# A change to a kernel

A Trainium2 kernel in raw Bass. Each change is traced through the code before it is run; then its result is given, and at the end why.

## The inputs

From the reference program:

~~~python
D_MODEL = 2048
BATCH = 1
SEQ = 256
DEPTH = 1
MIX_WIDTH = D_MODEL
ATT_HEADS = 8
ATT_HEAD_DIM = (MIX_WIDTH // 2) // ATT_HEADS
ATT_WIDTH = ATT_HEADS * ATT_HEAD_DIM
DILATED_CONFIGS = ((128, 1), (512, 4), (2048, 16))
RET_HEADS = 8
RET_V_DIM = (MIX_WIDTH - ATT_WIDTH) // RET_HEADS
RET_K_DIM = RET_V_DIM // 2
RET_QK_WIDTH = RET_HEADS * RET_K_DIM
RET_WIDTH = RET_HEADS * RET_V_DIM
RET_CHUNK = 128
IN_WIDTHS = (ATT_WIDTH, ATT_WIDTH, ATT_WIDTH, RET_QK_WIDTH, RET_QK_WIDTH, RET_WIDTH, RET_WIDTH)
IN_WIDTH = sum(IN_WIDTHS)
IN_SPLITS = tuple(int(i) for i in np.cumsum(IN_WIDTHS)[:-1])
D_FF = ((8 * D_MODEL // 3 + 255) // 256) * 256
N_ADA = 9
EPS = 1e-6
kernel_name = 'hybrid_dilated_attn_retention_macaron_adaln'
_drawn_inputs = setup_inputs
def setup_inputs(seed: int = 0) -> dict:
    key = jax.random.key(seed)
    ks = jax.random.split(key, 16)
    D = D_MODEL
    f32 = jnp.float32
    def nrm(k, shape, scale):
        return jax.random.normal(k, shape, f32) * scale
    def gain(k):
        return 1.0 + 0.01 * jax.random.normal(k, (DEPTH, D), f32)
    return {
        'x': jax.random.normal(ks[0], (BATCH, SEQ, D), f32),
        'c': jax.random.normal(ks[1], (BATCH, D), f32),
        'w_ada': nrm(ks[2], (DEPTH, D, N_ADA * D), 0.5 * D ** -0.5),
        'b_ada': nrm(ks[3], (DEPTH, N_ADA * D), 0.01),
        'g_ffn1': gain(ks[4]),
        'w1_gate': nrm(ks[5], (DEPTH, D, D_FF), D ** -0.5),
        'w1_up': nrm(ks[6], (DEPTH, D, D_FF), D ** -0.5),
        'w1_down': nrm(ks[7], (DEPTH, D_FF, D), D_FF ** -0.5),
        'g_mix': gain(ks[8]),
        'w_in': nrm(ks[9], (DEPTH, D, IN_WIDTH), D ** -0.5),
        'w_out': nrm(ks[10], (DEPTH, MIX_WIDTH, D), MIX_WIDTH ** -0.5),
        'g_ffn2': gain(ks[11]),
        'w2_gate': nrm(ks[12], (DEPTH, D, D_FF), D ** -0.5),
        'w2_up': nrm(ks[13], (DEPTH, D, D_FF), D ** -0.5),
        'w2_down': nrm(ks[14], (DEPTH, D_FF, D), D_FF ** -0.5),
        'g_final': 1.0 + 0.01 * jax.random.normal(ks[15], (D,), f32),
    }
def setup_inputs(seed=0):
    import zlib
    import numpy as np
    out = dict(_drawn_inputs(seed))
    spreads = {}
    factors = {'b_ada': 5.944, 'g_ffn1': 8.0, 'g_mix': 8.0, 'g_ffn2': 8.0, 'g_final': 5.49}
    for name, (base, spread) in spreads.items():
        noise = np.random.default_rng([zlib.crc32(name.encode()), seed]).standard_normal(out[name].shape)
        drawn = base * np.exp(spread * noise) if base else spread * noise
        out[name] = __import__('jax').numpy.asarray(drawn.astype(out[name].dtype))
    for name, factor in factors.items():
        out[name] = (out[name] * factor).astype(out[name].dtype)
    return out
~~~

## The kernel

This version passes the check below. Parts that the changes do not touch are left out, as marked.

~~~python
from contextlib import ExitStack
import numpy as np
import concourse.bass as bass
import concourse.mybir as mybir
F32 = mybir.dt.float32
F32R = mybir.dt.float32r
BF16 = mybir.dt.bfloat16
ALU = mybir.AluOpType
ACT = mybir.ActivationFunctionType
AX = mybir.AxisListType
P = 128
T = 256
D = 2048
DT = D // P
FF = 5632
GW = 512
NT = GW // P
KC = 2
CH = KC * GW
RING = 4
HEADS = 8
DK = 64
MIX_IN = 6144
# ... lines 24 to 28 left out
FA = 6
EARLY = 4
LATE = 2
SLICES = DT // KC
FIRST = 4
PART = 4
GATES = (2, 5, 8)
AQ, AK, AV, RQ, RK, RV, RG = 0, 8, 16, 24, 28, 32, 40
class Group:
    def __init__(self, kind, n, side, chunks, ahead=None, tile0=0, column=0):
        self.kind, self.n, self.side, self.chunks, self.count = kind, n, side, list(chunks), len(chunks)
        self.first, self.last = self.chunks[0], self.chunks[-1]
        self.ahead, self.tile0, self.column = ahead, tile0, column
GATE, UP, DOWN, IN, OUT = "gate", "up", "down", "in", "out"
def plan():
    groups, held, at = [], {}, 0
    numbers = {GATE: 0, UP: 0, DOWN: 0, IN: 0, OUT: 0}
    def add(kind, side, count, first, tile0=0, column=0, chunks=None):
# ... lines 47 to 53 left out
    at = 2 * FIRST * SLICES
# ... lines 55 to 57 left out
    for f in range(2):
        for first, bodies in ((FIRST if f == 0 else 0, FA), (FA, BODIES)):
# ... lines 60 to 63 left out
            tiles = (bodies - (0 if bodies == FA else FA)) * NT
# ... lines 65 to 67 left out
        if f == 0:
# ... lines 69 to 73 left out
            for q in range(4):
                add(OUT, q % 2, SLICES, at, column=q)
                at += SLICES
            marks["ffn2"] = at
    marks["end"] = at
    return groups, marks
GROUPS, MARKS = plan()
WHOLE, PARTED, LATER = GROUPS[:FIRST], GROUPS[FIRST:2 * FIRST], GROUPS[2 * FIRST:]
OPEN_END = 2 * FIRST * SLICES
ADA_FROM = FIRST * (PART + SLICES) - RING
# ... lines 84 to 90 stand in the diff
ADA_ORDER = ([16 * v + k for s in range(SLICES) for v in (1, 0) for k in (2 * s, 2 * s + 1)]
             + [16 * v + k for v in (2, 4, 3, 5, 7, 6, 8) for k in range(DT)])
ADA_PACE = ((ADA_FROM, 0), (MARKS["in"] - 8, 82), (MARKS["in"] + 6, 82), (MARKS["in"] + 33, 91),
            (MARKS["out"], 91), (MARKS["out"] + 20, 96), (MARKS["ffn2"] + 10, 96), (MARKS["ffn2"] + 78, 112))
def ada_chunks():
    at = []
    for (c0, n0), (c1, n1) in zip(ADA_PACE, ADA_PACE[1:]):
        at += [c0 + (c1 - c0) * (i + 1) // (n1 - n0) - 1 for i in range(n1 - n0)]
    return at
ADA_AT = ada_chunks()
ADA_EARLY = SLICES * 4
def vector_done(v):
    return ADA_AT[max(i for i, m in enumerate(ADA_ORDER) if m // DT == v) - ADA_EARLY]
def schedule():
    table = {}
    def put(chunk, *stages):
        table.setdefault(chunk, []).extend(stages)
    def boundary(n, res):
        c0 = NORM_AT[n] - TAIL + 1
        put(c0 - 10, ("warm_root", n))
# ... lines 111 to 128 stand in the diff
        put(vector_done(v) + 1, ("gate_col", layer))
    for n in (1, 2):
        put(NORM_AT[n] - 4, ("mod_scale", n))
    res = 0
    for g in GROUPS:
        e = g.last
        if g.kind == GATE:
# ... lines 136 to 166 left out
    for i, c in enumerate(ROT_AT):
# ... lines 168 to 170 left out
    for h in range(HEADS):
        put(RET_FROM + 2 * h, ("ret_scores", h))
        put(RET_FROM + 2 * h + 1, ("ret_out", h))
        put(RET_FROM + 2 * h + 2, ("stats", h))
# ... lines 175 to 181 stand in the diff
        put(RET_FROM + 20 + p, ("split_ret", p))
    for h in range(4, 8):
# ... lines 184 to 191 stand in the diff
    extra = {NORM_AT[n] + 1 + i: RING + i for n in (1, 2) for i in range(2)}
    slot, before, user, turn = [], [], {}, 0
    for c in range(CHUNKS):
        if c in extra:
            at = extra[c]
        else:
            at, turn = turn % RING, turn + 1
        slot.append(at)
        before.append(user.get(at))
        user[at] = c
# ... lines 202 to 208 stand in the diff
        i = 4 * s
        order += [("ada", i), ("ada", i + 1), ("ada", i + 2), ("w", i), ("w", i + 1), ("ada", i + 3), ("scale", s),
                  ("w", i + 2), ("low", s), ("w", i + 3)]
    i, start, end = 4 * PART, FIRST * PART, ADA_FROM
    pending = None
    for c in range(start, end):
        order.append(("w", c))
# ... lines 216 to 230 left out
def tables():
# ... lines 232 to 234 left out
    at = np.arange(T, dtype=np.float32).reshape(2, P).T[:, :, None]
# ... lines 236 to 239 left out
    count = sum(((dist >= 0) & (dist <= window) & (dist % dilation == 0)).astype(float)
# ... lines 241 to 246 left out
    return np.concatenate([part[n] for n, _ in TABLE], 1).astype(np.float32)
def build(nc, x_in, c_in, w_ada, b_ada, gains_in, g_final, w_all, table_in_hbm, out_t):
    with ExitStack() as ctx:
        def sb(name, shape, dt=F32):
            return ctx.enter_context(nc.sbuf_tensor(name, shape, dt))
# ... lines 252 to 262 stand in the diff
        s3 = sb("scratch3", [P, 2 * GW])
        tab = sb("table", [P, table_in_hbm.shape[1]])
        ada = sb("ada", [P, 9 * DT])
        gain = sb("gains", [P, 3, DT])
        scl = sb("mod_scale", [P, DT])
        c_col = sb("cond_col", [P, DT])
        c_row = sb("cond_row", [P, D])
        gate_row = sb("gate_row", [P, D])
        gate_col = sb("gate_col", [P, DT])
        ssq = sb("sum_squares", [P, 2, 4])
        total = sb("total_squares", [P, 2])
        part = sb("part_mean", [P, 2])
        warm = sb("warm", [P, 4])
        root = sb("root", [P, 2])
        rinv = sb("inverse_root", [P, 2])
        var = sb("var", [P, 3, 2 * HEADS])
        mv = sb("mean_var", [P, 2 * HEADS, 2])
        stats = sb("stats", [P, 2, 6])
        mx = sb("score_max", [P, 2, 2])
# ... lines 282 to 300 stand in the diff
            tb[name] = tab[:, at:at + n]
            at += n
        ident, eps, cos, sin = tb["ident"], tb["eps"], tb["cos"], tb["sin"]
        mask, count = tb["mask"], tb["count"]
        junk = s0[:, :].bitcast(BF16)
# ... lines 306 to 309 left out
        c_turned = sem("c_turned")
# ... lines 311 to 314 left out
        x_in_sem = [sem(f"x_in{t}") for t in range(2)]
        raw_in = [sem(f"raw_in{i}") for i in range(RING)]
        early_in = [sem(f"early_in{i}") for i in range(EARLY)]
        ada_in = [sem(f"ada_in{i}") for i in range(LATE)]
        c_ready = sem("c_ready")
# ... lines 320 to 328 left out
        hid_turned = sem("hid_turned")
        hid_hi = sem("hid_hi")
        hid_ready = sem("hid_ready")
        in_kept = sem("in_kept")
# ... lines 333 to 339 stand in the diff
        mod_hi = sem("mod_hi")
        gained = sem("gained")
        root_ready = sem("root_ready")
        scl_ready = sem("scl_ready")
        xn_ready = sem("xn_ready")
        xt_done = sem("xt_done")
        xt_kept = sem("xt_kept")
        mod_f32 = sem("mod_f32")
        mod_ready = sem("mod_ready")
# ... lines 349 to 385 left out
        def aside(g):
            at = (g.n - PARTED[0].n) * 2 * GW
# ... lines 388 to 395 left out
        def both(buf):
            return buf.rearrange("p (b n) -> p b n", b=2)
        def scaled(q):
            return (s1, s2)[q % 2]
# ... lines 400 to 411 stand in the diff
            hi, lo = (AQ + k, AK + k) if k < HEADS else (RV + k - HEADS, RG + k - HEADS)
            return proj_r[:, hi, :], proj_r[:, lo, :]
        def y_pair(p):
            return proj_r[:, RV + 2 * p:RV + 2 * p + 2, :], proj_r[:, RG + 2 * p:RG + 2 * p + 2, :]
# ... lines 416 to 425 left out
        def _(sp):
            def w_chunk(c):
                if c >= RING:
                    sp.wait_ge(lo_ready, c - RING + 1)
                sp.dma_start(raw[:, c % RING, :], w_all[c]).then_inc(raw_in[c % RING], 16)
            def early_tile(i):
                if i >= EARLY:
                    sp.wait_ge(ada_step, i - EARLY + 1)
                sp.dma_start(ada_early[:, i % EARLY, :], w_ada[i]).then_inc(early_in[i % EARLY], 16)
            def late_tile(i):
                if i - ADA_EARLY >= LATE:
                    sp.wait_ge(ada_step, i - LATE + 1)
                sp.dma_start(araw[:, i % LATE, :], w_ada[i]).then_inc(ada_in[i % LATE], 16)
            def gate_store(layer):
                sp.wait_ge(gate_ready, layer + 1)
                sp.dma_start(gate_hbm[layer].rearrange("(p j) -> p j", j=DT), gate_col[:, :]).then_inc(gate_out, 16)
            def gate_load(layer):
                sp.wait_ge(gate_out, 16 * layer + 16)
                if layer == 0:
                    sp.wait_ge(hid_turned, FIRST)
                else:
                    sp.wait_ge(res_free, (8, 12)[layer - 1])
# ... lines 448 to 458 stand in the diff
            for kind, n in OPENING:
                if kind == "ada" and n >= EARLY:
                    early_tile(n)
                elif kind == "w" and n >= RING:
                    w_chunk(n)
            late = {}
            for i in range(len(ADA_AT) - LATE):
                at = ADA_AT[i] + 8
                for n in (1, 2):
                    if ADA_AT[i] < NORM_AT[n] < ADA_AT[i + LATE]:
                        at = NORM_AT[n] + 12
# ... lines 470 to 475 left out
            for c in range(ADA_FROM, CHUNKS):
                w_chunk(c)
                for i in late.get(c, ()):
                    if c - 12 in (NORM_AT[1], NORM_AT[2]):
                        sp.wait_ge(w_free, c - 12 + 3)
# ... lines 481 to 485 left out
                if c == OPEN_END + 16:
                    sp.wait_ge(hid_f32, FIRST)
                    sp.dma_start(tab[:, EARLY_COLS:], table_in_hbm[:, EARLY_COLS:]).then_inc(table_in, 16)
                if c == CHUNKS - 60:
                    sp.wait_ge(ada_step, 9 * DT)
                    sp.dma_start(c_row[:, :], g_final.to_broadcast([P, D])).then_inc(final_in, 16)
            half = 2 * GW
            for t in range(2):
                sp.wait_ge(out_act, t + 1)
                sp.dma_start(out_t[:, t, 0:half], xs[:, t, 0:half]).then_inc(out_stored, 16)
                sp.wait_ge(out_dve, t + 1)
                sp.dma_start(out_t[:, t, half:], xs[:, t, half:]).then_inc(out_stored, 16)
            sp.wait_ge(out_stored, 64)
        @block.scalar
        def _(act):
            def w_hi(c):
                act.wait_ge(raw_in[c % RING], 16 * (c // RING + 1))
                if BEFORE[c] is not None:
                    act.wait_ge(w_free, BEFORE[c] + 1)
                if SLOT[c] >= RING:
                    act.wait_ge(ada_step, ada_done(c))
                nc.scalar.copy(w_parts(c)[0], raw[:, c % RING, :]).then_inc(hi_ready, 1)
            def set_group_aside(g):
                act.wait_ge(w_free, g.chunks[PART - 1] + 1)
                nc.scalar.copy(both(aside(g)), ps[:, 2 * g.side:2 * g.side + 2, :]).then_inc(set_aside, 1)
            def silu(b):
# ... lines 512 to 516 left out
                act.wait_ge(w_free, g.last + 1)
                if b >= FIRST:
                    act.wait_ge(hid_turned, b - 1)
                nc.scalar.activation(both(hid_buf(b)[:, :]), ps[:, 2 * g.side:2 * g.side + 2, :], ACT.Silu).then_inc(silu_ready, 1)
            def hid_high(b):
                act.wait_ge(hid_turned, b + 1)
                nc.scalar.copy(hid[:, hid_tiles(b), 0:T], by_tile(hid_bank(b), NT)).then_inc(hid_hi, 1)
            def in_keep(i):
                g = IN_GROUPS[i]
                act.wait_ge(w_free, g.last + 1)
                for t in range(2):
                    ins = nc.scalar.copy(proj[:, g.tile0:g.tile0 + NT, t * P:t * P + P],
                                         ps[:, 2 * g.side + t, :].rearrange("p (n i) -> p n i", i=P))
# ... lines 530 to 536 stand in the diff
                                               accum_out=ssq[:, t, q:q + 1])
                ins.then_inc(sq_ready, 1)
            def tail_squares(m):
                n, t = m // 2, m % 2
                act.wait_ge(res_step, 2 * (RES_AT[n] + 3) + t + 1)
                nc.scalar.activation(s2[:, t * GW:t * GW + GW], xs[:, t, 3 * GW:], ACT.Square,
                                     accum_out=ssq[:, t, 3:4]).then_inc(sq_ready, 1)
            def warm_root(n):
                nc.scalar.activation(warm[:, n:n + 1], eps[:, 0:1], ACT.Sqrt)
# ... lines 546 to 552 stand in the diff
                if q >= 2:
                    act.wait_ge(xt_done, 2 * (q - 2) + 2)
                for t in range(2):
                    ins = nc.scalar.activation(xn_buf(t, q), xs[:, t, GW * q:GW * q + GW], ACT.Copy, scale=rinv[:, t:t + 1])
                ins.then_inc(xn_ready, 1)
            def keep_x(j):
                act.wait_ge(xt_done, j + 1)
                nc.scalar.copy(xnt[:, 2 * j:2 * j + 2, :], by_tile(j, 2)).then_inc(xt_kept, 1)
            def modulate_first(j):
                act.wait_ge(const_in, 32)
                act.wait_ge(scl_ready, j + 1)
                act.wait_ge(xt_kept, j + 1)
                if j >= 2:
                    act.wait_ge(mod_ready, j - 1)
                for t, k in enumerate((2 * j, 2 * j + 1)):
                    ins = nc.scalar.activation(plain(j)[:, t * T:t * T + T], xnt[:, k, :], ACT.Identity, scale=scl[:, k:k + 1],
                                               bias=ada[:, k:k + 1])
                ins.then_inc(mod_f32, 1)
# ... lines 571 to 583 stand in the diff
                act.wait_ge(rinv_ready, 6 + t)
                act.wait_ge(gained, 2)
                nc.scalar.activation(xs[:, t, 0:2 * GW], xs[:, t, 0:2 * GW], ACT.Copy, scale=rinv[:, t:t + 1]).then_inc(out_act, 1)
            def keep_qk(n):
                act.wait_ge(qk_turned, n + 1)
                nc.scalar.copy(turned_pair(n), ps[:, 7, :].rearrange("p (n t) -> p n t", t=T)).then_inc(qk_kept, 1)
# ... lines 590 to 594 left out
            def keep_p(h):
# ... lines 596 to 598 left out
                nc.scalar.copy(att_buf(s1, h), ps[:, 5, 0:3 * P]).then_inc(pt_kept, 1)
            def att_hi(h):
                act.wait_ge(ao_done, h + 1)
                nc.scalar.copy(y_split(h)[0], ps[:, 6, 0:T]).then_inc(y_hi, 1)
            def keep_o(h):
                act.wait_ge(ro_done, h + 1)
                nc.scalar.copy(proj[:, RV + h, :], ps[:, 5, 0:T]).then_inc(ro_kept, 1)
            def std(half):
                act.wait_ge(var_ready, half + 1)
                c = slice(HEADS * half, HEADS * half + HEADS)
                nc.scalar.activation(var[:, 2, c], var[:, 1, c], ACT.Sqrt).then_inc(std_ready, 1)
            def silu_g(half):
                act.wait_ge(in_kept, len(IN_GROUPS) - 1 + half)
                g = proj[:, RG + 4 * half:RG + 4 * half + 4, :]
                nc.scalar.activation(g, g, ACT.Silu).then_inc(g_silu, 1)
            def ret_hi(p):
                act.wait_ge(y_turned, p + 1)
                nc.scalar.copy(y_pair(p)[0], by_tile(y_bank(p), 2)).then_inc(y_hi, 1)
            stage = {"silu": silu, "turn_hid": hid_high, "in_keep": in_keep, "squares": squares, "root": take_root,
                     "tail_squares": tail_squares, "warm_root": warm_root, "final": final, "mod": modulate, "turn_qk": keep_qk, "exp": exp, "turn_p": keep_p, "split_att": att_hi,
                     "ret_out": keep_o, "std": std, "silu_g": silu_g, "split_ret": ret_hi}
            act.wait_ge(c_in_sem, 16)
# ... lines 621 to 651 stand in the diff
                if kind == "scale" and n > 0:
                    pending = n
                elif kind == "w" and n >= FIRST:
                    w_hi(n)
                    if pending is not None:
                        modulate_first(pending)
# ... lines 658 to 667 left out
        def _(dve):
# ... lines 669 to 673 left out
            def w_lo(c):
                dve.wait_ge(hi_ready, c + 1)
                hi, lo = w_parts(c)
                nc.vector.tensor_tensor(lo, raw[:, c % RING, :], hi.bitcast(F32), ALU.subtract).then_inc(lo_ready, 1)
            def ada_tile(i):
                if i < ADA_EARLY:
                    dve.wait_ge(early_in[i % EARLY], 16 * (i // EARLY + 1))
                    src = ada_early[:, i % EARLY, :]
                else:
                    dve.wait_ge(ada_in[i % LATE], 16 * ((i - ADA_EARLY) // LATE + 1))
# ... lines 684 to 687 left out
                nc.vector.tensor_tensor_reduce(junk, src, c_row[:, :], 1.0, ada[:, m:m + 1], ALU.mult, ALU.add,
                                               ada[:, m:m + 1]).then_inc(ada_step, 1)
            def set_gate(layer):
                v = GATES[layer]
                dve.wait_ge(ada_step, max(i for i, m in enumerate(ADA_ORDER) if m // DT == v) + 1)
                if layer > 0:
                    dve.wait_ge(gate_out, 16 * layer)
                nc.vector.tensor_scalar(gate_col[:, :], ada[:, v * DT:v * DT + DT], (0.5, 1.0, 0.5)[layer], None,
                                        ALU.mult).then_inc(gate_ready, 1)
            def mod_scale(n, tiles=slice(0, DT), done=None):
                v = 3 * n + 1
                dve.wait_ge(ada_step, max(i for i, m in enumerate(ADA_ORDER) if m // DT in (v, v - 1)) + 1 if n else done)
                nc.vector.scalar_tensor_tensor(out=scl[:, tiles], in0=ada[:, v * DT + tiles.start:v * DT + tiles.stop], scalar=1.0,
                                               in1=gain[:, n, tiles], op0=ALU.add, op1=ALU.mult).then_inc(scl_ready, 1)
            def gate_sum(b):
                g = group(GATE, b)
                dve.wait_ge(w_free, g.last + 1)
                nc.vector.tensor_tensor(both(aside(g)), ps[:, 2 * g.side:2 * g.side + 2, :], both(aside(g)),
                                        ALU.add).then_inc(gate_summed, 1)
            def product(b):
                g, gate = group(UP, b), hid_source(b)
                dve.wait_ge(w_free, g.last + 1)
# ... lines 710 to 714 left out
                nc.vector.tensor_tensor(both(gate), both(gate), up, ALU.mult).then_inc(hid_f32, 1)
            def hid_low(b):
                dve.wait_ge(hid_hi, b + 1)
                tiles = hid_tiles(b)
                nc.vector.tensor_tensor(hid[:, tiles, T:2 * T], by_tile(hid_bank(b), NT), hid[:, tiles, 0:T].bitcast(F32),
                                        ALU.subtract).then_inc(hid_ready, 1)
            def residual(r):
                g = RES_GROUPS[r]
                cols = slice(GW * g.column, GW * g.column + GW)
                dve.wait_ge(w_free, g.last + 1)
# ... lines 725 to 732 left out
                for t in range(2):
                    nc.vector.tensor_tensor(xs[:, t, cols], xs[:, t, cols], s1[:, t * GW:t * GW + GW],
                                            ALU.add).then_inc(res_step, 1)
            def tail_residual(m):
# ... lines 737 to 741 left out
                else:
                    dve.wait_ge(w_free, g.last + 1)
                dve.wait_ge(res_step, 2 * r + t)
                part_sum = s1[:, t * GW:t * GW + GW]
                ins = nc.vector.tensor_tensor(part_sum, ps[:, 2 * g.side + t, :], gate_row[:, cols], ALU.mult)
                if t == 0:
                    then(ins)
                else:
                    ins.then_inc(res_free, 1)
# ... lines 751 to 757 stand in the diff
                n, t = m // 2, m % 2
                dve.wait_ge(root_ready, 2 * n + t)
                ins = nc.vector.reciprocal(rinv[:, t:t + 1], root[:, t:t + 1])
# ... lines 761 to 767 stand in the diff
                    ins = nc.vector.tensor_tensor(xs[:, t, cols], xs[:, t, cols], c_row[:, cols], ALU.mult)
                ins.then_inc(gained, 1)
            def final(t):
                if t == 0:
                    dve.wait_ge(gained, 3)
                x = xs[:, t, 3 * GW:]
                nc.vector.scalar_tensor_tensor(out=x, in0=x, scalar=rinv[:, t:t + 1], in1=c_row[:, 3 * GW:],
                                               op0=ALU.mult, op1=ALU.mult)
# ... lines 776 to 784 stand in the diff
                dve.wait_ge(mod_hi, j + 1)
                pair = xsp[:, 2 * j:2 * j + 2, :]
# ... lines 787 to 797 stand in the diff
                dve.wait_ge(sc_done, h + 1)
                if h >= 2:
                    dve.wait_ge(pt_done, h - 1)
                else:
                    dve.wait_ge(ada_step, ada_done(HEADS_FROM + 1))
                e = att_buf(s0, h)
                nc.vector.scalar_tensor_tensor(out=e, in0=ps[:, 4, 0:3 * P], scalar=ATT_SCALE, in1=mask,
                                               op0=ALU.mult, op1=ALU.add).then_inc(sc_masked, 1)
# ... lines 806 to 808 left out
                nc.vector.tensor_scalar(nmx[:, h % 2, :], mx[:, h % 2, :], -1.0, None, ALU.mult).then_inc(max_ready, 1)
# ... lines 810 to 821 left out
            def att_lo(h):
                dve.wait_ge(y_hi, h + 1)
                hi, lo = y_split(h)
                nc.vector.tensor_tensor(lo, ps[:, 6, 0:T], hi.bitcast(F32), ALU.subtract).then_inc(y_ready, 1)
            def rotated(i):
                dve.wait_ge(in_kept, RQ // NT + i + 1)
# ... lines 828 to 837 left out
                nc.vector.tensor_tensor(x, u, v, ALU.add).then_inc(rot_kept, 1)
            def decayed(h):
# ... lines 840 to 844 left out
                nc.vector.tensor_tensor(a[:, T:T + P], ps[:, 4, T:T + P], dec[:, 0:P], ALU.mult).then_inc(ra_kept, 1)
# ... lines 846 to 851 left out
            def inverse_var(half):
                c = slice(HEADS * half, HEADS * half + HEADS)
                then(nc.vector.tensor_scalar(var[:, 0, c], mv[:, c, 1], EPS, None, ALU.add))
                nc.vector.reciprocal(var[:, 1, c], var[:, 0, c]).then_inc(var_ready, 1)
# ... lines 856 to 861 left out
            def gated(h):
                dve.wait_ge(g_silu, h // 4 + 1)
                g = proj[:, RG + h, :]
                nc.vector.tensor_tensor(g, proj[:, RV + h, :], g, ALU.mult).then_inc(y_ret, 1)
            def ret_lo(p):
                dve.wait_ge(y_hi, HEADS + p + 1)
                hi, lo = y_pair(p)
                nc.vector.tensor_tensor(lo, by_tile(y_bank(p), 2), hi.bitcast(F32), ALU.subtract).then_inc(y_ready, 1)
            stage = {"ada": ada_tile, "gate_col": set_gate, "mod_scale": mod_scale, "gate_sum": gate_sum, "product": product, "hid_lo": hid_low,
                     "residual": residual, "tail_residual": tail_residual, "partial": partial, "inverse": inverse,
# ... lines 872 to 887 stand in the diff
                    mod_scale(0, slice(2 * n, 2 * n + 2), 4 * n + 4)
                else:
                    low_first(n)
            for c in range(ADA_FROM - RING, CHUNKS):
# ... lines 892 to 897 left out
        def _(pe):
            def product_chunk(c, x, k0, bank, first, last, tokens=(0, 1)):
                whole, rest = w_parts(c)
                for k in range(k0, k0 + KC):
                    at = (k - k0) * GW
                    hi, lo = whole[:, at:at + GW], rest[:, at:at + GW]
# ... lines 904 to 914 left out
            def mixed(k, t):
                hi, lo = y_split(k)
                return hi[:, t * P:t * P + P], lo[:, t * P:t * P + P]
            def banks_free(g):
# ... lines 919 to 924 left out
                else:
                    pe.wait_ge(res_free, RES_GROUPS.index(g) + 1)
            def turn_hid(b):
# ... lines 928 to 934 left out
                h, turned = hid_source(b), by_tile(hid_bank(b), NT)
                for n in range(NT):
                    for t in range(2):
                        ins = nc.tensor.transpose(turned[:, n, t * P:t * P + P], h[:, t * GW + n * P:t * GW + n * P + P], ident)
                ins.then_inc(hid_turned, 1)
            def turn_x(j):
                pe.wait_ge(xn_ready, j // 2 + 1)
                x = scaled(j // 2)
                for k in (2 * j, 2 * j + 1):
                    for t in range(2):
# ... lines 945 to 958 stand in the diff
                    pe.wait_ge(in_kept, AK // NT + n // NT + 1)
                else:
                    pe.wait_ge(rot_kept, 2)
                if n >= 1:
# ... lines 963 to 968 left out
            def scores(h):
# ... lines 970 to 976 left out
                nc.tensor.matmul(ps[:, 4, P:3 * P], q[:, P:T], k, start=True, stop=True).then_inc(sc_done, 1)
# ... lines 978 to 985 left out
            def attend(h):
                pe.wait_ge(pt_kept, h + 1)
                pe.wait_ge(in_kept, AV // NT + h // NT + 1)
# ... lines 989 to 994 left out
            def ret_scores(h):
# ... lines 996 to 1003 left out
                nc.tensor.matmul(ps[:, 4, T:T + P], k[:, P:T], q[:, P:T], start=True, stop=True).then_inc(ra_done, 1)
            def ret_out(h):
                pe.wait_ge(ra_kept, h + 1)
                pe.wait_ge(in_kept, RV // NT + h // NT + 1)
# ... lines 1008 to 1014 left out
                nc.tensor.matmul(ps[:, 5, P:T], a[:, T:T + P], v[:, P:T], start=False, stop=True).then_inc(ro_done, 1)
            def turn_y(p):
# ... lines 1017 to 1030 left out
            def operand(g, i):
                if g.kind in (GATE, UP) and g.n < FIRST:
                    pe.wait_ge(mod_ready, i + 1)
# ... lines 1034 to 1044 left out
            def chunk(g, i):
# ... lines 1046 to 1054 left out
                product_chunk(c, operand(g, i), KC * i, 2 * g.side, begins, i == g.count - 1)
                for name, n in SCHEDULE.get(c, ()):
                    if name in stage:
                        stage[name](n)
            def tail(g, n):
                for t in range(2):
                    for i in range(g.count - TAIL, g.count):
# ... lines 1062 to 1069 stand in the diff
                        ins.then_inc(half_done, 1)
            def head(g, n):
                banks_free(g.ahead)
                for t in range(2):
# ... lines 1074 to 1091 stand in the diff
                for i in slices:
                    for g in groups:
                        chunk(g, i)
            norm = 0
            for g in LATER:
                start, end = 0, g.count
                if g.first - 1 in (NORM_AT[1], NORM_AT[2]):
                    norm += 1
                    head(g, norm)
                    start = TAIL
                if g.last in NORM_AT.values():
# ... lines 1103 to 1109 stand in the diff
RES_AT = {1: 4, 2: 8, 3: 16}
TAIL_NUMBER = {7: 1, 11: 2, 19: 3}
def chunks(w):
    k, n = w.shape
    return w.reshape(k // (KC * P), KC, P, n // GW, GW).transpose(3, 0, 2, 1, 4).reshape(n // GW, k // (KC * P), P, CH)
# ... lines 1115 to 1122 left out
        if g.kind in (GATE, UP):
# ... lines 1124 to 1132 left out
def ada_in_order(w):
    w = w.T.reshape(9, D, D)
    tiles = [w[v].reshape(P, DT, D).transpose(1, 0, 2) if v in GATES else w[v].reshape(DT, P, D) for v in range(9)]
# ... lines 1136 to 1162 left out
~~~

## The check

Each version is built for the chip and then run in the instruction-level simulator with its race detector on. The run must end, and the outputs must be finite and agree with the reference within bounds. A version can fail by a data race, a semaphore race, a deadlock, NaN or inf, wrong values, a read of memory that it has not written, or a refusal by the build. The simulator fills memory that was never written with NaN and refuses most reads of bytes that still belong to an earlier tile.

## Change 1, to the kernel above

~~~diff
--- before.py
+++ after.py
@@ -84,7 +84,10 @@
 CHUNKS = MARKS["end"]
 NORM_AT = {1: MARKS["in"] - 1, 2: MARKS["ffn2"] - 1, 3: CHUNKS - 1}
 TAIL = 4
-UNITS = ((0, 0), (0, 1), (1, 0), (1, 1), (0, 2), (1, 2), (0, 3), (1, 3))
+QUARTERS = ((0, 0), (0, 1), (1, 0), (1, 1), (0, 2), (1, 2), (0, 3), (1, 3))
+UNITS = ((0, 0, 2), (0, 2, 2), (0, 4, 4), (1, 0, 2), (1, 2, 2), (1, 4, 4), (0, 8, 4), (1, 8, 4), (0, 12, 4), (1, 12, 4))
+NU = len(UNITS)
+FREED = {q: max(i for i, (t, k, _) in enumerate(UNITS) if QUARTERS.index((t, k // 4)) == q - 4) + 1 for q in range(4, 8)}
 HEADS_FROM = MARKS["in"] + 35
 ROT_AT = (MARKS["in"] + 57, MARKS["in"] + 65)
 RET_FROM = MARKS["in"] + 71
@@ -111,18 +114,18 @@
         sums = [(("tail_residual", 2 * res + t), ("tail_squares", 2 * n + t), ("root", 2 * n + t), ("inverse", 2 * n + t))
                 for t in range(2)]
         def units(name, *numbers):
-            return [(name, 8 * n + u) for u in numbers]
+            return [(name, (n, u)) for u in numbers]
         if n == 3:
             put(c0 + 3, *sums[0], ("final", 0), *sums[1], ("final", 1))
             return
         put(c0 + 1, *sums[0][1:3])
-        put(c0 + 2, sums[0][0], sums[0][3], *units("xn", 0, 1), *units("mod", 0, 1))
-        put(c0 + 3, *units("split_x", 0), sums[1][0], *units("split_x", 1), *sums[1][1:], *units("xn", 2, 3),
-            *units("mod", 2, 3))
-        put(c0 + 4, *units("split_x", 2, 3), *units("xn", 4, 5, 6, 7), *units("mod", 4, 5))
-        put(c0 + 5, *units("split_x", 4, 5), *units("mod", 6))
-        put(c0 + 6, *units("split_x", 6), *units("mod", 7))
-        put(c0 + 7, *units("split_x", 7))
+        put(c0 + 2, sums[0][0], sums[0][3], *units("xn", 0, 1), *units("mod", 0, 1, 2))
+        put(c0 + 3, *units("split_x", 0, 1), sums[1][0], *units("split_x", 2), *sums[1][1:], *units("xn", 2, 3),
+            *units("mod", 3, 4, 5))
+        put(c0 + 4, *units("split_x", 3, 4, 5), *units("xn", 4, 5, 6, 7), *units("mod", 6, 7))
+        put(c0 + 5, *units("split_x", 6, 7), *units("mod", 8))
+        put(c0 + 6, *units("split_x", 8), *units("mod", 9))
+        put(c0 + 7, *units("split_x", 9))
     for i, c in enumerate(ADA_AT):
         put(c, ("ada", ADA_EARLY + i))
     for layer, v in enumerate(GATES):
@@ -175,7 +178,7 @@
     put(RET_FROM + 9, ("std", 0))
     for h in range(4):
         put(RET_FROM + 11 + h, ("norm_o", h))
-    put(RET_FROM + 17, ("silu_g", 0), ("std", 1))
+    put(RET_FROM + 17, ("std", 1), ("silu_g", 0))
     for p in range(2):
         put(RET_FROM + 18 + p, ("gated", 2 * p), ("gated", 2 * p + 1))
         put(RET_FROM + 19 + p, ("turn_y", p))
@@ -184,8 +187,8 @@
         put(RET_FROM + 17 + h // 2, ("norm_o", h))
     for p in range(2, 4):
         put(RET_FROM + 25, *([("silu_g", 1)] if p == 2 else []), ("gated", 2 * p), ("gated", 2 * p + 1))
-        put(RET_FROM + 25 + p - 1, ("turn_y", p))
-        put(RET_FROM + 25 + p - 1, ("split_ret", p))
+        put(RET_FROM + 25 + p, ("turn_y", p))
+        put(RET_FROM + 25 + p, ("split_ret", p))
     return table
 SCHEDULE = schedule()
 def ring():
@@ -202,7 +205,7 @@
     return slot, before
 SLOT, BEFORE = ring()
 def opening():
-    order = [("ada", i) for i in range(4)] + [("scale", 0), ("w", 0), ("low", 0)]
+    order = [("ada", 0), ("ada", 1), ("inverse", 0), ("ada", 2), ("ada", 3), ("scale", 0), ("w", 0), ("low", 0)]
     order += [("w", 1), ("ada", 4), ("w", 2), ("ada", 5), ("w", 3), ("ada", 6), ("w", 4), ("w", 5), ("ada", 7), ("scale", 1),
               ("w", 6), ("low", 1), ("w", 7)]
     for s in range(2, PART):
@@ -252,11 +255,15 @@
         def sem(name):
             return ctx.enter_context(nc.semaphore(name))
         gate_hbm = nc.dram_tensor("gate_rows", (3, D), F32).ap()
-        xs = sb("residual", [P, 2, D])
+        HID_BYTES = FA * NT * 2 * T * 4
+        assert HID_BYTES == (MIX_IN // P) * T * 4 == EARLY * D * 4 + DT * T * 4
+        low = (nc.sbuf_base + 31) // 32 * 32
+        sb("stationary", [P, HID_BYTES // 4])
         xsp = sb("x_split", [P, DT, 2 * T], F32R)
-        raw = sb("w_raw", [P, RING, CH])
         whi = sb("w_hi", [P, RING, CH], F32R)
         wlo = sb("w_lo", [P, RING, CH], F32R)
+        xs = sb("residual", [P, 2, D])
+        raw = sb("w_raw", [P, RING, CH])
         s0 = sb("scratch0", [P, 2 * GW])
         s1 = sb("scratch1", [P, 2 * GW])
         s2 = sb("scratch2", [P, 2 * GW])
@@ -282,19 +289,16 @@
         nmx = sb("neg_max", [P, 2, 2])
         den = sb("den", [P, 2, 2])
         rden = sb("rden", [P, 2, 2])
-        HID_BYTES = FA * NT * 2 * T * 4
-        assert HID_BYTES == (MIX_IN // P) * T * 4 == EARLY * D * 4 + DT * T * 4
-        top = (nc.sbuf_usable_end - HID_BYTES) // 512 * 512
-        late_at = top - LATE * D * 4
+        late_at = (nc.sbuf_usable_end - LATE * D * 4) // 512 * 512
         assert nc.sbuf_base <= late_at, (nc.sbuf_base, late_at)
         araw = nc.alloc_sbuf_tensor_at("ada_raw", [P, LATE, D], F32, offset=late_at)
         whx = nc.alloc_sbuf_tensor_at("w_hi_ahead", [P, 2, CH], F32R, offset=late_at)
         wlx = nc.alloc_sbuf_tensor_at("w_lo_ahead", [P, 2, CH], F32R, offset=late_at + 2 * CH * 4)
-        hid = nc.alloc_sbuf_tensor_at("hidden", [P, FA * NT, 2 * T], F32R, offset=top)
-        proj = nc.alloc_sbuf_tensor_at("projections", [P, MIX_IN // P, T], F32, offset=top)
-        proj_r = nc.alloc_sbuf_tensor_at("projections_split", [P, MIX_IN // P, T], F32R, offset=top)
-        ada_early = nc.alloc_sbuf_tensor_at("ada_early", [P, EARLY, D], F32, offset=top)
-        xnt = nc.alloc_sbuf_tensor_at("x_turned", [P, DT, T], F32, offset=top + EARLY * D * 4)
+        hid = nc.alloc_sbuf_tensor_at("hidden", [P, FA * NT, 2 * T], F32R, offset=low)
+        proj = nc.alloc_sbuf_tensor_at("projections", [P, MIX_IN // P, T], F32, offset=low)
+        proj_r = nc.alloc_sbuf_tensor_at("projections_split", [P, MIX_IN // P, T], F32R, offset=low)
+        ada_early = nc.alloc_sbuf_tensor_at("ada_early", [P, EARLY, D], F32, offset=low)
+        xnt = nc.alloc_sbuf_tensor_at("x_turned", [P, DT, T], F32, offset=low + EARLY * D * 4)
         ps = ctx.enter_context(nc.psum_tensor("banks", [P, 8, 512], F32))
         tb, at = {}, 0
         for name, n in TABLE:
@@ -333,7 +337,6 @@
         res_free = sem("res_free")
         res_step = sem("res_step")
         sq_ready = sem("sq_ready")
-        sq1_ready = sem("sq1_ready")
         part_ready = sem("part_ready")
         rinv_ready = sem("rinv_ready")
         half_done = sem("half_done")
@@ -400,12 +403,24 @@
         def w_parts(c):
             at = SLOT[c]
             return (whi[:, at, :], wlo[:, at, :]) if at < RING else (whx[:, at - RING, :], wlx[:, at - RING, :])
-        def unit(m):
-            return (m // 8, *UNITS[m % 8], m % 8)
+        def unit_count(m):
+            return SLICES + NU * (m[0] - 1) + m[1] + 1
         def xn_buf(t, q):
             return scaled(q)[:, t * GW:t * GW + GW]
-        def xn_count(m):
-            return 4 + m - 8 + 1
+        def xn_count(n, t, q):
+            return 4 + 8 * (n - 1) + QUARTERS.index((t, q)) + 1
+        def turned(u):
+            t, k, count = UNITS[u]
+            return ps[:, 4 + QUARTERS.index((t, k // 4)) % 4, k % 4 * P:(k % 4 + count) * P]
+        def plain_unit(u):
+            t, k, count = UNITS[u]
+            at = 512 * (QUARTERS.index((t, k // 4)) % 2) + k % 4 * P
+            return s3[:, at:at + count * P]
+        def last_before(n, u):
+            quarter = QUARTERS.index((UNITS[u][0], UNITS[u][1] // 4)) - 2
+            if quarter < 0:
+                return SLICES + NU * (n - 1)
+            return SLICES + NU * (n - 1) + max(i for i, (t, k, _) in enumerate(UNITS) if QUARTERS.index((t, k // 4)) == quarter) + 1
         def plain(j):
             return s3[:, 512 * (j % 2):512 * (j % 2) + 512]
         def y_split(k):
@@ -448,11 +463,13 @@
                 sp.dma_start(gate_row[:, :], gate_hbm[layer:layer + 1].to_broadcast([P, D])).then_inc(gate_in, 16)
             sp.dma_start(c_col[:, :], c_in).then_inc(c_in_sem, 16)
             sp.dma_start(tab[:, 0:EARLY_COLS], table_in_hbm[:, 0:EARLY_COLS]).then_inc(ident_in, 16)
-            sp.dma_start(xs[:, 0, :], x_in[:, 0, :]).then_inc(x_in_sem[0], 16)
+            early_tile(0)
             sp.dma_start(ada[:, :], b_ada).then_inc(const_in, 16)
             sp.dma_start(gain[:, :, :], gains_in).then_inc(const_in, 16)
+            sp.dma_start(xs[:, 0, :], x_in[:, 0, :]).then_inc(x_in_sem[0], 16)
+            early_tile(1)
             sp.dma_start(xs[:, 1, :], x_in[:, 1, :]).then_inc(x_in_sem[1], 16)
-            for i in range(EARLY):
+            for i in range(2, EARLY):
                 early_tile(i)
             for c in range(RING):
                 w_chunk(c)
@@ -530,7 +547,7 @@
                 ins.then_inc(in_kept, 1)
             def squares(m):
                 n, q = m // 4, m % 4
-                act.wait_ge(sq_ready, 5 * n - 4 + q)
+                act.wait_ge(sq_ready, 5 * n - 3 + q)
                 for t in range(2):
                     act.wait_ge(res_step, 2 * (RES_AT[n] + q) + t + 1)
                     ins = nc.scalar.activation(s3[:, t * GW:t * GW + GW], xs[:, t, GW * q:GW * q + GW], ACT.Square,
@@ -546,7 +563,7 @@
             def take_root(m):
                 n, t = m // 2, m % 2
                 act.wait_ge(part_ready, n)
-                act.wait_ge(sq_ready, 5 * n - 4 + 3 + t + 1)
+                act.wait_ge(sq_ready, 5 * n - 3 + 3 + t + 1)
                 nc.scalar.activation(root[:, t:t + 1], ssq[:, t, 3:4], ACT.Sqrt, bias=part[:, t:t + 1],
                                      scale=1.0 / D).then_inc(root_ready, 1)
             def normed_first(q):
@@ -571,13 +588,14 @@
                 act.wait_ge(mod_f32, j + 1)
                 nc.scalar.copy(xsp[:, 2 * j:2 * j + 2, 0:T], plain(j).rearrange("p (n t) -> p n t", t=T)).then_inc(mod_hi, 1)
             def modulate(m):
-                n, t, q, u = unit(m)
+                n, u = m
+                t, k0, tiles = UNITS[u]
                 act.wait_ge(scl_ready, SLICES + n)
-                act.wait_ge(xt_done, m + 1)
-                act.wait_ge(mod_ready, m - 1)
-                for i in range(4):
-                    k = 4 * q + i
-                    ins = nc.scalar.activation(plain(u)[:, i * P:i * P + P], ps[:, 4 + u % 4, i * P:i * P + P], ACT.Identity,
+                act.wait_ge(xt_done, unit_count((n, max(i for i, (half, k, _) in enumerate(UNITS) if (half, k // 4) == (t, k0 // 4)))))
+                act.wait_ge(mod_ready, last_before(n, u))
+                for i in range(tiles):
+                    k = k0 + i
+                    ins = nc.scalar.activation(plain_unit(u)[:, i * P:i * P + P], turned(u)[:, i * P:i * P + P], ACT.Identity,
                                                scale=scl[:, k:k + 1], bias=ada[:, 3 * n * DT + k:3 * n * DT + k + 1])
                 ins.then_inc(mod_f32, 1)
             def final(t):
@@ -621,31 +639,31 @@
             nc.scalar.activation(c_col[:, :], c_col[:, :], ACT.Silu).then_inc(c_col_ready, 1)
             act.wait_ge(ident_in, 16)
             warm_root(0)
-            act.wait_ge(x_in_sem[0], 16)
-            nc.scalar.activation(ps[:, 0:4, :].rearrange("p b n -> p (b n)"), xs[:, 0, :], ACT.Square,
-                                 accum_out=ssq[:, 0, 0:1]).then_inc(sq_ready, 1)
             act.wait_ge(c_turned, 1)
-            nc.scalar.copy(c_row[:, :], ps[:, 4:8, :].rearrange("p b n -> p (b n)")).then_inc(c_ready, 1)
-            act.wait_ge(sq_ready, 1)
-            act.wait_ge(sq1_ready, 1)
+            nc.scalar.copy(c_row[:, 0:D // 2], ps[:, 4:6, :].rearrange("p b n -> p (b n)")).then_inc(c_ready, 1)
+            for t in range(2):
+                act.wait_ge(x_in_sem[t], 16)
+                nc.scalar.activation(ps[:, 0:4, :].rearrange("p b n -> p (b n)"), xs[:, t, :], ACT.Square,
+                                     accum_out=ssq[:, t, 0:1]).then_inc(sq_ready, 1)
+                act.wait_ge(sq_ready, t + 1)
             nc.scalar.activation(root[:, :], ssq[:, :, 0], ACT.Sqrt, bias=eps[:, 0:1], scale=1.0 / D).then_inc(root_ready, 1)
             act.wait_ge(rinv_ready, 1)
             normed_first(0)
             normed_first(1)
             keep_x(0)
             keep_x(1)
+            w_hi(0)
+            modulate_first(0)
             normed_first(2)
             keep_x(2)
             keep_x(3)
+            w_hi(1)
             normed_first(3)
-            w_hi(0)
-            modulate_first(0)
             keep_x(4)
             keep_x(5)
-            w_hi(1)
+            w_hi(2)
             keep_x(6)
             keep_x(7)
-            w_hi(2)
             w_hi(3)
             pending = None
             for kind, n in OPENING:
@@ -751,7 +769,7 @@
                     dve.wait_ge(res_free, r + 1)
                 nc.vector.tensor_tensor(xs[:, t, cols], xs[:, t, cols], part_sum, ALU.add).then_inc(res_step, 1)
             def partial(n):
-                dve.wait_ge(sq_ready, 5 * n - 1)
+                dve.wait_ge(sq_ready, 5 * n)
                 then(nc.vector.tensor_reduce(total[:, :], ssq[:, :, 0:3], AX.X, ALU.add))
                 nc.vector.tensor_scalar(part[:, :], total[:, :], 1.0 / D, EPS, ALU.mult, ALU.add).then_inc(part_ready, 1)
             def inverse(m):
@@ -761,7 +779,7 @@
                 ins.then_inc(rinv_ready, 1)
                 dve.wait_ge(rinv_ready, 2 * n + t)
             def final_gain(q):
-                dve.wait_ge(sq_ready, 5 * 3 - 4 + q + 1)
+                dve.wait_ge(sq_ready, 5 * 3 - 3 + q + 1)
                 dve.wait_ge(final_in, 16)
                 cols = slice(GW * q, GW * q + GW)
                 for t in range(2):
@@ -776,9 +794,10 @@
                 x = xs[:, t, 2 * GW:3 * GW]
                 nc.vector.tensor_scalar(x, x, rinv[:, t:t + 1], None, ALU.mult).then_inc(out_dve, 1)
             def normed(m):
-                n, t, q, u = unit(m)
+                n, (t, q) = m[0], QUARTERS[m[1]]
                 if q >= 2:
-                    dve.wait_ge(xt_done, 8 * n + UNITS.index((t, q - 2)) + 1)
+                    last = max(u for u, (half, k, _) in enumerate(UNITS) if half == t and k // 4 == q - 2)
+                    dve.wait_ge(xt_done, unit_count((n, last)))
                 nc.vector.tensor_scalar(xn_buf(t, q), xs[:, t, GW * q:GW * q + GW], rinv[:, t:t + 1], None,
                                         ALU.mult).then_inc(xn_ready, 1)
             def low_first(j):
@@ -787,11 +806,11 @@
                 nc.vector.tensor_tensor(pair[:, :, T:2 * T], plain(j).rearrange("p (n t) -> p n t", t=T),
                                         pair[:, :, 0:T].bitcast(F32), ALU.subtract).then_inc(mod_ready, 1)
             def split_x(m):
-                n, t, q, u = unit(m)
-                y = plain(u).rearrange("p (n t) -> p n t", t=P)
-                hi = xsp[:, 4 * q:4 * q + 4, t * P:t * P + P]
-                lo = xsp[:, 4 * q:4 * q + 4, T + t * P:T + t * P + P]
-                dve.wait_ge(mod_f32, m + 1)
+                t, k, tiles = UNITS[m[1]]
+                y = plain_unit(m[1]).rearrange("p (n t) -> p n t", t=P)
+                hi = xsp[:, k:k + tiles, t * P:t * P + P]
+                lo = xsp[:, k:k + tiles, T + t * P:T + t * P + P]
+                dve.wait_ge(mod_f32, unit_count(m))
                 then(nc.vector.tensor_copy(hi, y))
                 nc.vector.tensor_tensor(lo, y, hi.bitcast(F32), ALU.subtract).then_inc(mod_ready, 1)
             def mask_scores(h):
@@ -872,16 +891,16 @@
                      "final_gain": final_gain, "final": final, "xn": normed, "split_x": split_x, "mask": mask_scores,
                      "probs": probs, "split_att": att_lo, "rotate": rotated, "ret_scores": decayed, "stats": head_stats,
                      "std": inverse_var, "norm_o": norm_o, "gated": gated, "split_ret": ret_lo}
-            dve.wait_ge(x_in_sem[1], 16)
-            nc.vector.tensor_tensor_reduce(junk, xs[:, 1, :], xs[:, 1, :], 1.0, 0.0, ALU.mult, ALU.add,
-                                           ssq[:, 1, 0:1]).then_inc(sq1_ready, 1)
-            dve.wait_ge(root_ready, 1)
-            nc.vector.reciprocal(rinv[:, :], root[:, :]).then_inc(rinv_ready, 1)
-            dve.wait_ge(c_ready, 1)
+            dve.wait_ge(c_turned, 2)
+            nc.vector.tensor_copy(c_row[:, D // 2:], ps[:, 6:8, :].rearrange("p b n -> p (b n)")).then_inc(c_ready, 1)
+            dve.wait_ge(c_ready, 2)
             dve.wait_ge(const_in, 32)
             for kind, n in OPENING:
                 if kind == "ada":
                     ada_tile(n)
+                elif kind == "inverse":
+                    dve.wait_ge(root_ready, 1)
+                    nc.vector.reciprocal(rinv[:, :], root[:, :]).then_inc(rinv_ready, 1)
                 elif kind == "w":
                     w_lo(n)
                 elif kind == "scale":
@@ -945,14 +964,16 @@
                         ins = nc.tensor.transpose(ps[:, j, k % 2 * T + t * P:k % 2 * T + t * P + P],
                                                   x[:, t * GW + k % 4 * P:t * GW + k % 4 * P + P], ident)
                 ins.then_inc(xt_done, 1)
-            def turn_unit(m):
-                n, t, q, u = unit(m)
-                pe.wait_ge(xn_ready, xn_count(m))
-                if u >= 4:
-                    pe.wait_ge(mod_f32, m - 3)
-                x = xn_buf(t, q)
-                for i in range(4):
-                    ins = nc.tensor.transpose(ps[:, 4 + u % 4, i * P:i * P + P], x[:, i * P:i * P + P], ident)
+            def turn_unit(n, u):
+                t, k, tiles = UNITS[u]
+                quarter = QUARTERS.index((t, k // 4))
+                pe.wait_ge(xn_ready, xn_count(n, t, k // 4))
+                if quarter >= 4:
+                    pe.wait_ge(mod_f32, SLICES + NU * (n - 1) + FREED[quarter])
+                x = xn_buf(t, k // 4)
+                for i in range(tiles):
+                    at = (k % 4 + i) * P
+                    ins = nc.tensor.transpose(turned(u)[:, i * P:i * P + P], x[:, at:at + P], ident)
                 ins.then_inc(xt_done, 1)
             def turn_qk(n):
                 if n < HEADS:
@@ -1062,8 +1083,8 @@
                         if t == 0:
                             pe.wait_ge(lo_ready, g.chunks[i] + 1)
                         if t == 1 and i == g.count - 1 and n < 3:
-                            turn_unit(8 * n)
-                            turn_unit(8 * n + 1)
+                            for u in range(3):
+                                turn_unit(n, u)
                         ins = product_chunk(g.first + i, halves(hid) if g.kind == DOWN else mixed, KC * i, 2 * g.side, False,
                                             i == g.count - 1, (t,))
                     if t == 0:
@@ -1074,18 +1095,22 @@
                     for i in range(TAIL):
                         if t == 0:
                             pe.wait_ge(lo_ready, g.first + i + 1)
-                            if i >= 2:
-                                turn_unit(8 * n + i)
-                        if i % 2 == 0:
-                            pe.wait_ge(mod_ready, 8 * n + 2 * t + i // 2 + 1)
+                            if i == 2:
+                                turn_unit(n, 3)
+                                turn_unit(n, 4)
+                            elif i == 3:
+                                turn_unit(n, 5)
+                        if (t, 2 * i) in [unit[:2] for unit in UNITS]:
+                            pe.wait_ge(mod_ready, unit_count((n, [unit[:2] for unit in UNITS].index((t, 2 * i)))))
                         product_chunk(g.first + i, halves(xsp), KC * i, 2 * g.side, i == 0, False, (t,))
                         if t == 1:
-                            turn_unit(8 * n + TAIL + i)
+                            turn_unit(n, 6 + i)
             pe.wait_ge(ident_in, 16)
             pe.wait_ge(c_col_ready, 1)
             for k in range(DT):
                 ins = nc.tensor.transpose(ps[:, 4 + k // 4, k % 4 * P:k % 4 * P + P], c_col[:, k:k + 1].to_broadcast([P, P]), ident)
-            ins.then_inc(c_turned, 1)
+                if k % 8 == 7:
+                    ins.then_inc(c_turned, 1)
             for j in range(8):
                 turn_x(j)
             for groups, slices in ((PARTED, range(PART)), (WHOLE, range(SLICES)), (PARTED, range(PART, SLICES))):
@@ -1103,7 +1128,7 @@
                     end -= TAIL
                 for i in range(start, end):
                     if start and i % 2 == 0:
-                        pe.wait_ge(mod_ready, 8 * norm + min(i + 2, 8))
+                        pe.wait_ge(mod_ready, unit_count((norm, 7 if i == TAIL else NU - 1)))
                     chunk(g, i)
                 if end < g.count:
                     tail(g, norm + 1)
~~~

### Trace

1. Diff in order.
- UNITS becomes ten (half, first tile, count) triples; QUARTERS, NU=10 and FREED are new.
- Schedule: xn/mod/split_x take tuples; std(1) goes before silu_g(0); turn_y and split_ret for p=2,3 go one chunk later.
- opening(): gains ("inverse",0) after ada 1.
- SBUF: "stationary" is allocated first; hid, proj, proj_r, ada_early, xnt move to `low`; late_at moves up; xs and raw are reordered.
- sq1_ready is dropped; sq_ready offsets rise by one.
- New helpers: unit_count, turned (banks 4-7), plain_unit (s3), last_before.
- SP: early_tile(0) and (1) are issued sooner.
- ScalarE opening: half of c_row, both squares, w_hi/modulate_first order. VectorE opening: other half of c_row, later reciprocal.
- PE: turn_unit, tail, head, c_turned incremented twice, and the mod_ready wait after head.

2. UNITS by hand. Quarter numbers: (0,0)=0, (0,1)=1, (1,0)=2, (1,1)=3, (0,2)=4, (1,2)=5, (0,3)=6, (1,3)=7. Units 0,1 are quarter 0; 2 is 1; 3,4 are 2; 5 is 3; 6,7,8,9 are 4,5,6,7. FREED = {4:2, 5:3, 6:5, 7:6}. Together the units cover 16 tiles in each half, so no xsp tile is left out.

3. Banks: `4 + QUARTERS.index(...) % 4` gives units 0,1 bank 4, 2 bank 5, 3,4 bank 6, 5 bank 7, then 6,7,8,9 banks 4,5,6,7. Can ScalarE read unit 0 while PE writes unit 1 in bank 4? The Trainium skill's PSUM page makes that an error for any overlap on one bank and quadrant. modulate waits on the last unit of the quarter: for u=0, xt_done >= 8+0+1+1=10 at n=1, which is unit 1. Bank 6 likewise waits for unit 4. Reuse: unit 6 waits mod_f32 >= 8+2, both readers of bank 4; unit 8 waits 8+5, units 3,4; unit 9 waits 8+6. Every reader is covered.

4. s3 halves: quarter%2 picks the 512 columns. last_before at n=1: u=0,1,2 → 8; u=3,4 → 10; u=5 → 11; u=6 → 13; u=7 → 14; u=8 → 15; u=9 → 16. From u=3 on, each is exactly the split_x count that drains the same half; 8 is the total of the opening's `low` calls. For n=2 the base is 18 = 8+10, the total after norm 1. No overwrite of an unread value.

5. xn buffers. xn 4 = (0,2) overwrites the s1 part of (0,0) and waits for unit 1 (xt_done 10). xn 5 = (1,2) waits unit 4, xn 6 = (0,3) waits unit 2, xn 7 = (1,3) waits unit 5. xn_count gives 5..12 in order at n=1, which is the issue order 0,1,2,...,7. The readers are finished in each case.

6. Does PE read xsp too early? head chunk i covers tiles 2i, 2i+1. t=0: i=0 waits unit 0, i=1 unit 1, i=2 unit 2; i=3 uses tiles 6,7 of unit 2. t=1: units 3,4,5. After head, i=4 (tiles 8,9, both halves) waits unit_count((norm,7)); i=6 waits unit 9. All covered.

7. Deadlock in that boundary? The tail turns 0,1,2, needing only xn 0,1 at c0+2. VectorE c0+3: split 0,1, residual, split 2, inverse, xn 2,3. ScalarE c0+3: tail_squares, root, mod 3,4,5. mod 3 needs unit 4, turned in head at i=2, which needs mod_ready of units 0,1 and xn quarter 2. mod 5 needs unit 5 at i=3, after PE has waited on split 2, itself fed by mod 2 at c0+2. xn 5 at c0+4 needs unit 4, not anything of c0+4. Replacing each old unit by its pieces yields the same schedule, so no new cycle appears. The VectorE and ScalarE chunk loops are left out.

8. sq_ready: the opening gives 2, both from ScalarE; each norm adds three squares and two tail squares. squares at n=1, q=0 waits 2; partial(1) waits 5; take_root waits 6, then 7; squares at n=2 starts at 7; final_gain waits 13 at n=3, q=0, where 12+1=13. Root reads ssq after the wait for 2. Counts agree.

9. c_row: PE increments c_turned after k=7 (banks 4,5) and k=15 (banks 6,7). ScalarE at 1 reads banks 4,5 while PE writes 6,7: different banks. VectorE at 2 reads 6,7 in fp32, which it may. `dve.wait_ge(c_ready, 2)` needs both increments, in either order, so it is unambiguous. Could turn_x(6) overwrite bank 6 before VectorE has read it? It waits xn_ready 4, behind rinv_ready 1, and the reciprocal follows VectorE's c_ready 2 wait. Banks 4,5 are read by ScalarE before its normed_first; PE needs xn_ready 3 for turn_x(4). Banks 0-3 take the square outputs, complete before the sq_ready waits. Ordered.

10. Opening deadlock? VectorE: ada 0, ada 1, reciprocal (root_ready 1), ada 2, 3, scale 0, w_lo(0), low 0. ScalarE's root needs only x and the c row. Then normed_first(0),(1), keep_x, w_hi(0), modulate_first(0) waits scl_ready 1: ada 0-3 from the preloaded tiles. low 0 waits mod_hi 1, given by that call. w_lo(1) waits w_hi(1), which is behind keep_x(3), needing turn_x(3) and xn_ready 2; nothing there waits on VectorE. normed_first(2) waits xt_done 2. SP and ScalarE loops skip "inverse". `mod_scale(0, ..., 4)` still follows ada 3. It runs through.

11. Is xs[:,1] read by VectorE later without its own x wait? ScalarE waited x_in_sem[1] before root; VectorE passes root_ready. Ordered transitively. Bias and gains: const_in 32 still precedes both uses.

12. Space: HID_BYTES = 24*512*4 = 49152 = 96*512. It is added at the bottom and late_at rises by exactly 49152, so the gap is unchanged apart from at most 31 bytes of padding. whx 8192 + wlx 8192 = 16384 = araw. Does `low` match where "stationary" lands? It is rounded to 32, the padding stated for SBUF allocations; the aliases stay within its 49152 bytes: 32768+16384 for ada_early and xnt. Alias sharing is as before, only moved as a block.

13. std(1) first: var_ready 2 comes from VectorE's own std stage at +17, whose needs (stats 7 at +16) precede g_silu; gated(0) at +18 waits g_silu 1 later. No cycle.

14. turn_y(2),(3) now follow chunks out+2 and out+3 (RET_FROM+25 = in+96 = out). y pair p is used at chunk 4+p of the first OUT group: out+6, out+7. PE turns before those in program order, and ScalarE and VectorE split at the same chunk numbers. The operand wait and y_bank are in left-out lines; nothing printed conflicts.

15. Names: `turned` in turn_hid is a local and shadows harmlessly; sq1_ready has no printed use left. modulate, normed and split_x unpack tuples, matching `(name, (n, u))`; turn_unit takes two arguments at every call.

16. No fault found. The riskiest new access is ScalarE's read of a half-filled bank 4 or 6, closed by the max(...) in modulate's xt_done wait; next is bank 6,7 reuse in the opening, closed by the placement of the reciprocal after c_ready 2. The residual risk lies in left-out waits and in aliasing "stationary". A pass is expected.

Verdict before the run: it passes the check (chance of passing: 88 in 100).

### Result

The version passed the check. It also gave the right result on a Trainium2 chip.

## Why change 1 passed

A near version failed with a data race:

~~~text
PsumBankConflict: PSUM bank conflict (core 0): Activation READ(banks) and the earlier PE WRITE(banks) both use PSUM bank 4, partitions 0-31, and nothing orders them: the earlier instruction is PE instruction #3302 and engine Activation is only synchronized with PE instructions through #3300.
Prior Instruction I-10478 :  PE Matmult out=[dt.float32@banks_set+2432:[[4096, 128], [1, 128]]] in=[dt.float32@table_set:[[3458, 128], [1, 128]], dt.float32@scratch1_set+384:[[1024, 128], [1, 128]]] start_tensor_calc=True stop_tensor_calc=True is_transpose=True tile_size=(128, 128) tile_position=(0, 0)  update:S[xt_done]++1
[cut]
~~~

From that version to this one:

~~~diff
--- before.py
+++ after.py
@@ -592,5 +592,5 @@
                 t, k0, tiles = UNITS[u]
                 act.wait_ge(scl_ready, SLICES + n)
-                act.wait_ge(xt_done, unit_count(m))
+                act.wait_ge(xt_done, unit_count((n, max(i for i, (half, k, _) in enumerate(UNITS) if (half, k // 4) == (t, k0 // 4)))))
                 act.wait_ge(mod_ready, last_before(n, u))
                 for i in range(tiles):
~~~

The easiest place to break is the split of a four-tile quarter into two units that share one PSUM bank. `turned(u)` sends units 0 and 1 to bank 4 and units 3 and 4 to bank 6, so ScalarE could read unit 0's columns while PE transposes unit 1 into the same bank.

The near version waited for `unit_count(m)`, which is 9 for unit 0 at n=1. Its message names an Activation READ and PE instruction #3302, both on bank 4, with Activation synchronized only through #3300. The PE output starts at element 2432 = 4*512 + 384, the fourth tile of bank 4. Its input is `scratch1` at 384, and it increments `xt_done`. That is the last transpose of a second unit; #3300 is likely the last transpose of unit 0. The message does not print the Activation instruction; it is likely a `modulate` of unit 0.

The passing line takes `max(i ...)` over the units of one quarter. Unit 0 therefore waits for 10 and unit 3 for 13, when the bank's transposes are complete. In the other direction, `FREED` makes PE wait for the readers before it reuses banks 4 to 7.

The deciding rule is that two engines may not use one bank and quadrant unordered, even in disjoint columns. It comes from the message and from the Trainium skill's PSUM page.

The trace in hindsight. The forecast was right. Step 3 decided it: it asked about a read of a half-filled bank 4 and closed it with the wait for 10, the very line that the near version lacks.

Step 10 is false in "nothing there waits on VectorE". `w_hi(1)` also stands behind `modulate_first(0)`, which waits `scl_ready` 1 from VectorE. VectorE issues that `mod_scale` before `w_lo(1)`, so there is still no cycle.

Step 12 assumed how the builder places "stationary"; steps 7 and 14 leaned partly on left-out loops and on `y_bank`. The passing run found no fault from any of these, nor from the split `c_row` copy or the later `turn_y`.

To carry over. When work on one PSUM bank is split into smaller units with their own semaphore counts, check that a reader on another engine waits for the last write to the whole bank, not only for the columns it reads, or that the later writes wait for that reader.
